# A change to a kernel

A Trainium2 kernel in Tile. Each change is traced through the code before it is run; then its result is given, and at the end why.

## The reference

~~~python
import math
import jax, jax.numpy as jnp
from jax import lax
import numpy as np
D_MODEL = 2048
BATCH = 1
SEQ = 256
DEPTH = 1
N_HEADS = 16
QK_NOPE_DIM = 128
ROPE_DIM = 64
V_HEAD_DIM = 128
Q_LORA_RANK = 512
KV_LORA_RANK = 512
MLA_WIDTH = N_HEADS * V_HEAD_DIM
CONV_WIDTH = D_MODEL
CONV_K = 3
ROPE_THETA = 10000.0
RMS_EPS = 1e-6
BLOCK_Q = 128
IN_SPLIT = [
    Q_LORA_RANK,
    KV_LORA_RANK,
    ROPE_DIM,
    MLA_WIDTH,
    CONV_WIDTH,
    CONV_WIDTH,
    CONV_WIDTH,
    CONV_WIDTH,
    D_MODEL,
    D_MODEL,
]
IN_TOTAL = sum(IN_SPLIT)
kernel_name = "hybrid_mla_shortconv_gated_merge"
def _rmsnorm(x, g):
    xf = x.astype(jnp.float32)
    r = lax.rsqrt(jnp.mean(xf * xf, axis=-1, keepdims=True) + RMS_EPS)
    return (xf * r * g.astype(jnp.float32)).astype(x.dtype)
def _rope_tables(positions):
    inv_freq = ROPE_THETA ** (-jnp.arange(0, ROPE_DIM, 2, dtype=jnp.float32) / ROPE_DIM)
    ang = positions.astype(jnp.float32)[..., None] * inv_freq
    return jnp.cos(ang), jnp.sin(ang)
def _apply_rope(x, cos, sin):
    xf = x.astype(jnp.float32)
    x1, x2 = jnp.split(xf, 2, axis=-1)
    out = jnp.concatenate([x1 * cos - x2 * sin, x1 * sin + x2 * cos], axis=-1)
    return out.astype(x.dtype)
def _causal_mla_attention(q_nope, q_rope, k_nope, k_rope, v):
    b, s, h, _ = q_nope.shape
    nb = s // BLOCK_Q
    scale = 1.0 / math.sqrt(QK_NOPE_DIM + ROPE_DIM)
    qn_blocks = q_nope.reshape(b, nb, BLOCK_Q, h, QK_NOPE_DIM).transpose(1, 0, 2, 3, 4)
    qr_blocks = q_rope.reshape(b, nb, BLOCK_Q, h, ROPE_DIM).transpose(1, 0, 2, 3, 4)
    key_pos = jnp.arange(s, dtype=jnp.int32)
    def one_block(args):
        qn, qr, blk = args
        sc = (jnp.einsum('bqhd,bkhd->bhqk', qn, k_nope)
              + jnp.einsum('bqhr,bkr->bhqk', qr, k_rope)).astype(jnp.float32) * scale
        q_pos = blk * BLOCK_Q + jnp.arange(BLOCK_Q, dtype=jnp.int32)
        mask = key_pos[None, :] <= q_pos[:, None]
        sc = jnp.where(mask[None, None], sc, -jnp.inf)
        p = jax.nn.softmax(sc, axis=-1).astype(v.dtype)
        return jnp.einsum('bhqk,bkhd->bqhd', p, v)
    out = lax.map(one_block, (qn_blocks, qr_blocks, jnp.arange(nb, dtype=jnp.int32)))
    return out.transpose(1, 0, 2, 3, 4).reshape(b, s, h, V_HEAD_DIM)
def setup_inputs(seed: int = 0) -> dict:
    key = jax.random.key(seed)
    ks = jax.random.split(key, 16)
    f32 = jnp.float32
    def w(k, shape, fan_in):
        return jax.random.normal(k, shape, f32) * (fan_in ** -0.5)
    def gain(k, n):
        return 1.0 + 0.02 * jax.random.normal(k, (n,), f32)
    x = jax.random.normal(ks[0], (BATCH, SEQ, D_MODEL), f32)
    start = jax.random.randint(ks[1], (BATCH, 1), 0, 1024, dtype=jnp.int32)
    positions = start + jnp.arange(SEQ, dtype=jnp.int32)[None, :]
    return {
        "x": x,
        "positions": positions,
        "pre_norm_g": gain(ks[2], D_MODEL),
        "w_in": w(ks[3], (D_MODEL, IN_TOTAL), D_MODEL),
        "q_a_norm_g": gain(ks[4], Q_LORA_RANK),
        "w_q_b": w(ks[5], (Q_LORA_RANK, N_HEADS * (QK_NOPE_DIM + ROPE_DIM)), Q_LORA_RANK),
        "kv_a_norm_g": gain(ks[6], KV_LORA_RANK),
        "w_kv_b": w(ks[7], (KV_LORA_RANK, N_HEADS * (QK_NOPE_DIM + V_HEAD_DIM)), KV_LORA_RANK),
        "conv_w": w(ks[8], (CONV_K, CONV_WIDTH), CONV_K),
        "w_o_mla": w(ks[9], (MLA_WIDTH, D_MODEL), MLA_WIDTH),
        "w_o_conv": w(ks[10], (CONV_WIDTH, D_MODEL), CONV_WIDTH),
        "w_out": w(ks[11], (D_MODEL, D_MODEL), D_MODEL),
        "post_norm_g": gain(ks[12], D_MODEL),
    }
def reference(x, positions, pre_norm_g, w_in, q_a_norm_g, w_q_b, kv_a_norm_g, w_kv_b,
              conv_w, w_o_mla, w_o_conv, w_out, post_norm_g):
    b, s, _ = x.shape
    cos, sin = _rope_tables(positions)
    for _layer in range(DEPTH):
        h = _rmsnorm(x, pre_norm_g)
        proj = jnp.einsum('bsd,de->bse', h, w_in)
        cuts = [int(c) for c in np.cumsum(IN_SPLIT)[:-1]]
        (q_a, c_kv, k_rope, z_mla, c_in, b_gate, c_gate, z_conv,
         g_mla, g_conv) = jnp.split(proj, cuts, axis=-1)
        q = jnp.einsum('bsr,re->bse', _rmsnorm(q_a, q_a_norm_g), w_q_b)
        q = q.reshape(b, s, N_HEADS, QK_NOPE_DIM + ROPE_DIM)
        q_nope, q_rope = q[..., :QK_NOPE_DIM], q[..., QK_NOPE_DIM:]
        kv = jnp.einsum('bsr,re->bse', _rmsnorm(c_kv, kv_a_norm_g), w_kv_b)
        kv = kv.reshape(b, s, N_HEADS, QK_NOPE_DIM + V_HEAD_DIM)
        k_nope, v = kv[..., :QK_NOPE_DIM], kv[..., QK_NOPE_DIM:]
        q_rope = _apply_rope(q_rope, cos[:, :, None, :], sin[:, :, None, :])
        k_rope = _apply_rope(k_rope, cos, sin)
        attn = _causal_mla_attention(q_nope, q_rope, k_nope, k_rope, v)
        attn = attn.reshape(b, s, MLA_WIDTH) * jax.nn.silu(z_mla)
        y_mla = jnp.einsum('bse,ed->bsd', attn, w_o_mla)
        u = c_gate * c_in
        u_pad = jnp.pad(u, ((0, 0), (CONV_K - 1, 0), (0, 0)))
        conv = sum(conv_w[k] * u_pad[:, k:k + s] for k in range(CONV_K))
        y_conv = jnp.einsum('bse,ed->bsd', b_gate * conv * jax.nn.silu(z_conv), w_o_conv)
        merged = jax.nn.sigmoid(g_mla) * y_mla + jax.nn.sigmoid(g_conv) * y_conv
        out = jnp.einsum('bsd,de->bse', merged, w_out)
        x = x + _rmsnorm(out, post_norm_g)
    return x
_drawn_inputs = setup_inputs
def setup_inputs(seed=0):
    import zlib
    import numpy as np
    out = dict(_drawn_inputs(seed))
    spreads = {}
    factors = {'q_a_norm_g': 8.0, 'kv_a_norm_g': 8.0, 'post_norm_g': 4.103}
    for name, (base, spread) in spreads.items():
        noise = np.random.default_rng([zlib.crc32(name.encode()), seed]).standard_normal(out[name].shape)
        drawn = base * np.exp(spread * noise) if base else spread * noise
        out[name] = __import__('jax').numpy.asarray(drawn.astype(out[name].dtype))
    for name, factor in factors.items():
        out[name] = (out[name] * factor).astype(out[name].dtype)
    return out
~~~

## The kernel

This version passes the check below. Parts that the changes do not touch are left out, as marked.

~~~python
import math
from contextlib import ExitStack
import numpy as np
import concourse.bass as bass
import concourse.tile as tile
from concourse import mybir
from concourse._compat import with_exitstack
from concourse.masks import make_causal_mask, make_identity
F32 = mybir.dt.float32
F32R = mybir.dt.float32r
I32 = mybir.dt.int32
AF = mybir.ActivationFunctionType
ALU = mybir.AluOpType
PSUM = bass.MemoryType.PSUM
P = 128
S = 256
NT = S // P
D = 2048
KD = D // P
H = 16
# ... lines 21 to 23 left out
R = 512
# ... lines 25 to 27 left out
HV = 4
# ... lines 29 to 32 left out
UNIT = 2048
LINE = 32
HALF = UNIT // 2
SQ = S // 4
XW = S + R
PV = {}
# ... lines 39 to 53 left out
    for _ in range(n):
# ... lines 55 to 65 left out
def tile_layer(ctx: ExitStack, tc: tile.TileContext, xw, w0, xb, x, pos, pvec, post_g, wc, wz, wcv, wkr, wqk, wqr, wv, cwr, wsq, xf, out):
# ... lines 67 to 69 left out
    const = ctx.enter_context(tc.tile_pool(name="const", bufs=1))
# ... lines 71 to 77 left out
    wpool = ctx.enter_context(tc.tile_pool(name="wpool", bufs=1))
# ... lines 79 to 81 left out
    def add(ap, width=UNIT):
# ... lines 83 to 94 left out
    order = []
# ... lines 96 to 104 left out
        elif i in ("a", "r", "v"):
# ... lines 106 to 118 left out
    def load_raw(i):
# ... lines 120 to 125 left out
        elif i in (1, 2):
            pieces = [(j * XW, (j + 1) * XW, xb[2 * i - 1 + j]) for j in range(2)]
        elif i in u_first:
# ... lines 129 to 140 left out
    def split_unit(i):
        t, w = raws.pop(i), plan[i][1]
        parts = []
        if i == u_kr:
            t = t[:, :w].rearrange("p (k c) -> p k c", k=KD)
            for h in range(2):
                both = wpool.tile([P, HALF], F32R, name=f"whi{i}_{h}", tag="whi", bufs=5)
                both = both[:, :].rearrange("p (k j c) -> p k j c", k=KD // 2, j=2)
                ks = slice(h * KD // 2, (h + 1) * KD // 2)
                split_act(both[:, :, 0], both[:, :, 1], t[:, ks])
                parts.append(both.rearrange("p k j c -> p k (j c)"))
            splits[i] = parts
# ... lines 153 to 162 left out
        for h in range(0, w, HALF):
            n = min(HALF, w - h)
            if u_out[3, 0] <= i < u_out[3, 3]:
                both = spool.tile([P, 2, HALF], F32R, name=f"whl{i}_{h}", tag=LAST[len(last_parts)], bufs=1)
                last_parts.append(both)
                hi, lo = both[:, 0, :], both[:, 1, :]
            else:
                hi = wpool.tile([P, HALF], F32R, name=f"whi{i}_{h}", tag="whi", bufs=5)
                lo = wpool.tile([P, HALF], F32R, name=f"wlo{i}_{h}", tag="wlo", bufs=5)
            split_act(hi[:, :n], lo[:, :n], t[:, h : h + n], i in (u_head[0][1], *u_first, *u_d[0][2][:2]), i in (u_grp["r", 0], u_grp["v", 0], u_head[0][0]))
            parts.append((hi, lo))
        splits[i] = parts
# ... lines 175 to 187 left out
    def pieces(parts):
        def piece(j, n):
            o = j * n
            h, o = o // HALF, o % HALF
            return parts[h][0][:, o : o + n], parts[h][1][:, o : o + n]
# ... lines 193 to 200 left out
    def products(items, **kw):
        for ps, (ah, al), (bh, _), first, _ in items:
            matmul(ps, ah, bh, start=first, stop=False, **kw)
            matmul(ps, al, bh, start=False, stop=False, **kw)
        for ps, (ah, _), (_, bl), _, last in items:
            matmul(ps, ah, bl, start=False, stop=last, **kw)
    def first_parts(blocks):
        for ps, w, both, first, _ in blocks:
            matmul(ps[:, :], w[0], both, start=first, stop=False)
    def second_parts(blocks):
        for ps, w, both, _, last in blocks:
            matmul(ps[:, :S], w[1], both[:, :S], start=False, stop=last)
    def split_act(hi, lo, src, keep=False, later=False):
        a = nc.scalar.activation(hi, src, AF.Copy)
        b = nc.vector.tensor_tensor(lo, src, hi.bitcast(F32), op=ALU.subtract)
        if keep:
            tc.keep_in_program_order(a)
        if keep or later:
            tc.keep_in_program_order(b)
    pv = const.tile([P, -(-PV_N // LINE) * LINE + S], F32, name="pv")
    nc.scalar.dma_start(out=pv[:, :], in_=pvec)
    x_first = pv[:, -(-PV_N // LINE) * LINE :]
    def col(name, k=0):
        o, _ = PV[name]
        return pv[:, o + k : o + k + 1]
    const.tile([P, P], F32, name="place")
    mhalf = const.tile([P, 1], F32, name="mhalf")
    nc.gpsimd.memset(mhalf[:, :], -0.5)
    hpi = const.tile([P, 1], F32, name="hpi")
    nc.gpsimd.memset(hpi[:, :], math.pi / 2)
    warm = const.tile([P, 1], F32, name="warm")
    nc.scalar.activation(warm[:, :], mhalf[:, :], AF.Sigmoid)
    idle = bank("idle", tag="st", bufs=1)
    one = nc.const_aps.tensor(1.0, [P, P], F32)
# ... lines 235 to 242 stand in the diff
    r_col, r_sq = r_both[:, :NT], r_both[:, NT : 2 * NT]
    main = ctx.enter_context(ExitStack())
    hp = main.enter_context(tc.tile_pool(name="hp", bufs=1, reuse_waits="tile"))
    def both_tile(n, i):
        return hp.tile([P, 4, 2 * S], F32R, name=f"{n}_both{i}", tag=f"both{i}", bufs=1)
    class Both:
        def __init__(self, n):
            self.tiles = [both_tile(n, i) for i in range(4)]
        def __getitem__(self, key):
            p, k, s = key
            return self.tiles[k // 4][p, k % 4, s]
    x_both = Both("x")
    fstack = ctx.enter_context(ExitStack())
    fp = fstack.enter_context(tc.tile_pool(name="fp", bufs=1, side="right"))
    at_f = fp.tile([P, H, S], F32, name="at_f")
    cv_f = fp.tile([P, KD, S], F32, name="cv_f")
    bstack = ctx.enter_context(ExitStack())
    bp = bstack.enter_context(tc.tile_pool(name="bp", bufs=1, side="right"))
    estack = main.enter_context(ExitStack())
    early_pool = estack.enter_context(tc.tile_pool(name="early_pool", bufs=1))
    lstack = ctx.enter_context(ExitStack())
# ... lines 264 to 269 stand in the diff
    for o in (0, 2 * P):
        make_causal_mask(nc, mask[:, o : o + P], mask_val=MASKED)
    lat_f = {n: at_f[:, 4 * i : 4 * i + 4, :].rearrange("p (t k) s -> p t (k s)", t=NT) for i, n in enumerate(("qa", "ckv"))}
    kr_f, kr_g = at_f[:, 8, :], at_f[:, 9, :]
    x_tok = cv_f[:, :, :].rearrange("p (t k) s -> p t (k s)", t=NT)
    n = 2 * XW // S
    for i, area in enumerate((cv_f[:, :n, :], cv_f[:, n : 2 * n, :], at_f[:, H - n :, :])):
        early[u_qa[3 + i]] = area.rearrange("p k s -> p (k s)")
    def temp(name, shape=(P, S), dt=F32, bufs=2, tag=None):
        tag, n = tag or name.rstrip("0123456789_"), shape[-1]
        if n % LINE == 0:
            return bp.tile(list(shape), dt, name=name, tag=tag, bufs=bufs)
        return bp.tile([P, -(-n // LINE) * LINE], dt, name=name, tag=tag, bufs=bufs)[:, :n]
    def turned(src, via, n, far=None, queue=nc.gpsimd):
        via = via[:, : P * n]
        v = via.rearrange("p (q k x) -> p q k x", q=4, k=n)
        nc.vector.transpose(v.rearrange("p q k x -> p k q x"), src)
        if far is None:
            far = dram.tile([P, P * n], F32, name="far", tag=f"far{n}", bufs=4)[:, :]
        def go():
            f = far.rearrange("(q y) (i m) -> i y q m", q=4, i=4)
            for i in range(4):
                m = via[32 * i : 32 * i + 32, :].rearrange("y (q m) -> y q m", q=4)
                tc.keep_in_program_order(queue.dma_start(out=f[i], in_=m))
        def come(dst):
            tc.keep_in_program_order(queue.dma_start(out=dst, in_=far))
        return go, come
# ... lines 297 to 300 left out
    def split_scaled(dst, src, k):
        if k < 3:
            a = nc.vector.tensor_scalar(dst[:, k, :S], src, col("pre_g", k), None, op0=ALU.mult)
# ... lines 304 to 306 left out
        tc.keep_in_program_order(
            nc.vector.scalar_tensor_tensor(
                dst[:, k, S:], src, col("pre_g", k), dst[:, k, :S].bitcast(F32), op0=ALU.mult, op1=ALU.subtract
            )
        )
    def squares(name, chunks):
        ss = temp(f"ss_{name}", (P, NT), tag="rms_s")
        for t, (src, junk) in enumerate(chunks):
# ... lines 315 to 322 left out
    def input_norm():
        ss = squares("x", [(x_tok[:, t, :], x_tok[:, t, :]) for t in range(NT)])
        v = temp("v_x", (P, NT), tag="rms_v")
        nc.vector.tensor_scalar(v[:, :], ss[:, :], 1.0 / D, EPS, op0=ALU.mult, op1=ALU.add)
        inverse_root(r_col[:, :], v[:, :])
        nc.vector.tensor_tensor(r_sq[:, :], r_col[:, :], r_col[:, :], op=ALU.mult)
        rt = temp("r_turned", (P, LINE), bufs=1)
        temp("pad_n", (P, S - LINE), bufs=1)
# ... lines 331 to 340 left out
    def whole(dst, ps):
        t = temp("half")
        nc.scalar.activation(t[:, :], ps[:, S:], AF.Copy)
        nc.vector.tensor_tensor(dst, ps[:, :S], t[:, :], op=ALU.add)
    def rows(dst):
        tc.keep_in_program_order(nc.vector.tensor_tensor(dst, dst, r_x[:, :], op=ALU.mult))
    for n, shape, bufs in (("qn_hi", (P, HG, S), 1), ("qn_lo", (P, HG, S), 1), ("kn", (P, 2, HG, S), 1), ("qr", (P, HG, S), 2)):
        for i in range(bufs):
            temp(f"{n}_place{i}", shape, F32R, bufs, tag=n)
    for n in ("rp_a", "rp_b"):
        temp(f"{n}_place", bufs=1, tag=n)
    tables_pi = temp("ta_i", (P, SQ), I32, 1)
    def tables():
        pi = tables_pi
        y, n1, n2, r = (temp(f"ta_{n}", (P, SQ), bufs=1) for n in "ymnr")
        def scale(*a, **kw):
            tc.keep_in_program_order(nc.gpsimd.tensor_scalar(*a, **kw))
        def minus(*a):
            tc.keep_in_program_order(nc.gpsimd.tensor_tensor(*a, op=ALU.subtract))
        tc.keep_in_program_order(nc.gpsimd.tensor_copy(y[:, :], pi[:, :]))
        scale(r[:, :], y[:, :], col("freq"), None, op0=ALU.mult)
        def less(r, n, c):
            scale(y[:, :], n[:, :], c, None, op0=ALU.mult)
# ... lines 364 to 366 left out
        scale(y[:, :], r[:, :], inv, None, op0=ALU.mult)
        scale(n1[:, :], y[:, :], big, big, op0=ALU.add, op1=ALU.subtract)
        minus(n2[:, :], y[:, :], n1[:, :])
        scale(n2[:, :], n2[:, :], small, small, op0=ALU.add, op1=ALU.subtract)
        for w, c in TERMS:
            less(r, (n1, n2)[w], c)
        scale(n1[:, :], r[:, :], inv, small, op0=ALU.mult, op1=ALU.add)
        scale(n1[:, :], n1[:, :], small, None, op0=ALU.subtract)
# ... lines 375 to 397 left out
    def rope(src, dst, keep=False):
# ... lines 399 to 414 left out
    def latent_norm(name, pss, then=None):
# ... lines 416 to 425 left out
        for t in range(NT):
            nc.scalar.activation(f[:, t, :], pss[t][:, :], AF.Copy, scale=r[:, t : t + 1])
            go, _ = turned(f[:, t, :], temp("cw", (P, 512), bufs=2), 4, far[:, t * R : (t + 1) * R], nc.sync)
# ... lines 429 to 476 left out
    def pair(name, shape, bufs=1):
# ... lines 478 to 552 left out
    def softmax(h, sc, wide_sc, behind):
# ... lines 554 to 566 left out
        nb = temp("nb", (P, NT))
# ... lines 568 to 570 left out
        nc.vector.tensor_scalar(nb[:, :], mx[:, :], -SCALE, None, op0=ALU.mult)
# ... lines 572 to 578 left out
        for t in range(NT):
            o = slice(t * P, (2 * t + 1) * P)
            nc.vector.tensor_scalar(p[:, o], p[:, o], rs[:, t : t + 1], None, op0=ALU.mult)
        go, come = turned(p[:, :], temp("via", (P, 3 * P), bufs=1), 3)
        go()
        return p, lambda: come(p[:, :])
    def turn(p):
        pt = temp("pt", (P, 2, 3 * P), F32R, 1)
# ... lines 587 to 589 left out
    def values(h, pt):
# ... lines 591 to 594 left out
        both = o[:, :].rearrange("p (i q) -> p i q", i=2)
        mm = matmul
        mm(both, vv[0][:, 0, vs], pt[:, :, :S], start=True, stop=False)
# ... lines 598 to 600 left out
        mm(both[:, :, P:], vv[0][:, 1, vs], pt[:, :, S:], start=False, stop=True)
        at = at_t[:, h // HV, :, :].rearrange("p t (i k x) -> p t i k x", i=4, k=HV)[:, :, :, j, :]
        f = temp("f")
        whole(f[:, :], o)
        nc.vector.tensor_tensor(at, f[:, :].rearrange("p (t i x) -> p t i x", t=NT, i=4), at, op=ALU.mult)
# ... lines 606 to 611 left out
    far_at, far_cv, far_m = (
        [dram.tile([P, NT * 512], F32, name=f"far_{n}{g}") for g in range(4)] for n in ("at", "cv", "m")
# ... lines 614 to 621 left out
    def gates(v, i):
        if i == 0:
            z_ps["now"] = [bank(f"z{v}_{t}") for t in range(NT)]
        quarter(z_ps["now"], take(u_gate[v][i]), i)
    def gates_done(v):
        for t in range(NT):
            ps, g, r = z_ps["now"][t], at_t[:, v, t, :], r_col[:, t : t + 1]
            nc.scalar.activation(g, ps[:, :], AF.Sigmoid, scale=r)
            now = nc.vector.scalar_tensor_tensor(g, ps[:, :], r, g, op0=ALU.mult, op1=ALU.mult)
            if v == 0:
                tc.keep_in_program_order(now)
    def gates_turn(v, t):
        g = at_t[:, v, t, :]
        go, come = turned(g, temp("cw", (P, 512), bufs=2), 4)
        go()
        return lambda: come(g)
    cv_t = cv_f[:, :, :].rearrange("p (j t k) s -> p j t (k s)", j=4, t=NT)
    cv_ps = {}
    def channels(h, i):
        if i == 0:
            cv_ps["now"] = [bank(f"cv{h}_{t}", tag="cv", bufs=2) for t in range(NT)]
        quarter(cv_ps["now"], take(u_head[h][i]), i)
        if h == H - 2 and i in (0, 2):
            u = u_first[i // 2]
            tc.keep_in_program_order(nc.sync.dma_start(out=early[u][:, :], in_=plan[u][0]))
        if i == 3:
            if h == H - 1:
# ... lines 649 to 653 left out
    def channels_done(j, n):
        for t in range(NT):
            ps, r = cv_ps["now"][t], r_col[:, t : t + 1]
            w, u = cv_w[:, t, :], cv_t[:, j, t, :]
            if n == 0:
                nc.scalar.activation(u, ps[:, :], AF.Copy, scale=r)
            elif n == 1:
                nc.vector.scalar_tensor_tensor(u, ps[:, :], r, u, op0=ALU.mult, op1=ALU.mult)
            elif n == 2:
                nc.scalar.activation(w, ps[:, :], AF.Copy, scale=r)
            else:
                g = temp("cg", (P, 512), bufs=1)
                nc.scalar.activation(g[:, :], ps[:, :], AF.Sigmoid, scale=r)
                nc.vector.scalar_tensor_tensor(g[:, :], ps[:, :], r, g[:, :], op0=ALU.mult, op1=ALU.mult)
                nc.vector.tensor_tensor(w, w, g[:, :], op=ALU.mult)
    def channels_join(j, t):
        u, w = cv_t[:, j, t, :], cv_w[:, t, :]
        nc.vector.tensor_tensor(u, u, w, op=ALU.mult)
        via = temp("cw", (P, 512), bufs=2) if t else temp("mv2", (P, 512), bufs=1, tag="mv2x")
# ... lines 673 to 705 stand in the diff
    FORMS = ("11", "5", "6", "7", "22", "3", "12")
    far_form = {n: dram.tile([P, KH * 2 * P], F32, name=f"far_form{n}") for n in FORMS}
# ... lines 708 to 714 stand in the diff
                    nc.sync.dma_start(
                        out=area[:, i], in_=xf[i][:, c * kq * S : (c + 1) * kq * S].rearrange("p (k s) -> p k s", k=kq)
                    )
                )
            yield
            yield
            for i in range(2):
                for k in range(kq):
                    x = area[:, i, k, :]
                    nc.scalar.activation(x, x, AF.Copy, scale=col("pre_g", KH * i + kq * c + k))
            x = area[:, :, :, :].rearrange("p i k s -> p (i k) s")
            nc.vector.tensor_tensor(x, x, r_x[:, :].unsqueeze(1).to_broadcast([P, 2 * kq, S]), op=ALU.mult)
# ... lines 727 to 737 stand in the diff
                    nc.vector.tensor_tensor(lo, src, hi.bitcast(F32), op=ALU.subtract)
                else:
                    nc.vector.scalar_tensor_tensor(lo, src, sign, hi.bitcast(F32), op0=ALU.mult, op1=ALU.subtract)
                w = kq * 2 * P
                return lambda: tc.keep_in_program_order(
                    nc.sync.dma_start(
                        out=far_form[n][:, c * w : (c + 1) * w], in_=f[:, :, :, :].rearrange("p k j c -> p (k j c)").bitcast(F32)
                    )
# ... lines 746 to 753 stand in the diff
                if following:
                    tt(*following)
                yield
                go()
        while True:
            yield
    form, sums = {}, {}
    def bring_form(n):
        tc.keep_in_program_order(
            nc.sync.dma_start(
                out=form[n][:, :, :, :].rearrange("p k j c -> p (k j c)").bitcast(F32), in_=far_form[n][:, :]
# ... lines 765 to 767 left out
    tap, coming, ps_by_head = None, [], {}
    def arrive():
        coming.pop(0)()
    def score(h, later=False):
        made_here = scores(h)
        def rest():
            ps_by_head[h], come = made_here(later)
            coming.append(come)
        return rest if later else rest()
    def turned_unit(far, both, first, tag=None, queue=nc.sync):
        box = []
        def load():
            name = f"turned_{both.name}{first}"
# ... lines 781 to 784 left out
            for i, f in enumerate(far):
                tc.keep_in_program_order(queue.dma_start(out=t[:, i * 1024 : (i + 1) * 1024], in_=f[:, :]))
            box.append(t)
        def split(i):
            def go(keep=False):
                for t in range(NT):
                    o = i * 1024 + t * 512
                    split_turned(box[0][:, o : o + 512], both[first + i], t, keep)
            return go
        return [[load if i == 0 else None, split(i), None, None] for i in range(len(far))]
    def split_turned(src, both, t, keep=False):
        ts, lo = slice(t * P, (t + 1) * P), slice(t * P + S, (t + 1) * P + S)
        split_act(quarters(both[:, :, ts]), quarters(both[:, :, lo]), by_rows(src, 4), keep)
# ... lines 798 to 804 left out
            return list.__getitem__(self, i)
    at_b, cv_b = (Late(n, lambda i, n=n: both_tile(n, i)) for n in ("at", "cv"))
    at_u = [u for a, b in ((0, 2), (2, 3), (3, 4)) for u in turned_unit(far_at[a:b], at_b, a)]
    cv_u = [u for a, b in ((0, 2), (2, 4)) for u in turned_unit(far_cv[a:b], cv_b, a)]
    for h in range(H):
        v, at = divmod(h, HV)
# ... lines 811 to 820 stand in the diff
                if v == 0 and i == 0:
                    ckv_come()
                elif v == 0 and i == 1:
                    key_rope()
                elif v == 0 and i == 2:
                    latent_split("qa", qa, "q_g")
                elif v and i == 0:
                    arrive()
                elif v and i == 1:
                    pt = turn(ps_by_head.pop(h - 1))
                elif v and i == 2:
                    o = values(h - 1, pt)
                    next(o)
# ... lines 834 to 836 left out
                elif v and i == 3:
                    next(tap)
# ... lines 839 to 843 left out
        if h == 0:
            ahead(u_grp["r", 0])
            for i in first:
                finish_all(make(*i))
        if at == 2:
            score(h)
# ... lines 850 to 856 stand in the diff
        if at in (1, 3) and h < H - 1:
            arrive()
        if at == 0:
            coming.append(gates_turn(v, 0))
        channels(h, 1)
        if at == 0:
            arrive()
            coming.append(gates_turn(v, 1))
        else:
# ... lines 866 to 872 stand in the diff
        if h < H - 2:
            next(form_steps)
# ... lines 875 to 883 stand in the diff
        if at:
            steps.append(values(h - 1, pt))
        for g in steps:
            next(g)
        if not at:
            arrive()
            if v:
                coming.append(channels_join(v - 1, 0))
        ahead_by_one = at in (0, 2) and h < H - 2
        if ahead_by_one:
            rest = score(h + 1, later=True)
        finish_all(*steps[::-1])
        if h == H - 1:
# ... lines 897 to 900 left out
        if at == 2 and h < H - 2:
            next(tap)
        while len(coming) > ahead_by_one and h < H - 1:
            arrive()
        if h == H - 1:
# ... lines 906 to 920 stand in the diff
    wides = right.enter_context(tc.tile_pool(name="wides", bufs=1, side="right", reuse_waits="tile"))
    spool = right.enter_context(tc.tile_pool(name="spool", bufs=1, side="right", reuse_waits="tile"))
    LAST = ("f5", "f6", "rb0", "rc0", "rc1", "rb1")
    last_parts = []
    def form_tile(pool, n):
# ... lines 926 to 932 left out
    form["5"] = form_tile(spool, "5")
    first_sums("rb")
    for n in ("3", "12"):
        form[n] = form_tile(spool, n)
    first_sums("rc")
    for n in ("6", "7", "22"):
        form[n] = form_tile(spool, n)
    def wide(name, tag, bufs=1):
        return wides.tile([P, 512], F32, name=name, tag=tag, bufs=bufs)
    kept = {}
    def keep(key, t):
        kept[key] = dram.tile([P, 512], F32, name="kept_" + "_".join(map(str, key)))
        tc.keep_in_program_order(nc.sync.dma_start(out=kept[key][:, :], in_=t[:, :]))
    def again(key, t):
        tc.keep_in_program_order(nc.gpsimd.dma_start(out=t[:, :], in_=kept[key][:, :]))
    seq, pending, now = [], {}, [0]
    def later(n, fn):
        pending.setdefault(now[0] + n, []).append(fn)
    def unit(load=None, split=None, mm=None, after=None):
        seq.append([load, split, mm, after])
    def plain(i, pss, both, kk, after=None):
# ... lines 954 to 962 left out
        def mm(w):
            if kk == 0:
                pss.extend(bank(f"sq{i}_{t}") for t in range(NT))
            products([
                (
                    pss[t][:, :], [both(k)[:, o + t * P : o + (t + 1) * P] for o in (0, S)], w(k - 4 * kk, 512),
# ... lines 969 to 973 left out
    def block(c, n, both, afters, last):
        pss = []
        out = []
        for kk in range(4):
            plain(u_d[c][n][kk], pss, both, kk, (lambda: last(pss)) if kk == 3 else afters.get(kk))
            out.append(seq.pop())
# ... lines 980 to 985 left out
    def branch_block(c, both, n, combine):
        sums_of[n, c] = []
        def last(pss):
            for t in range(NT):
                sums_of[n, c].append(pss[t])
                meet((n, c), t, combine)
        return block(c, n, lambda k: both[k // 4][:, k % 4, :], {}, last)
    def weigh(nc_, t):
# ... lines 994 to 1005 stand in the diff
        if (c, t) not in fetched:
            fetch()
# ... lines 1008 to 1015 stand in the diff
        banks, raw, res = {}, {}, {}
        def load(b, k, tag):
            def go():
                t = sums.pop((tag, k % 2)) if (tag, k % 2) in sums else sum_tile(f"b{i}_{b}_{k}", tag, k % 2)
                tc.keep_in_program_order(nc.sync.dma_start(out=t[:, :], in_=wsq[n, c + b, k]))
                raw[b, k] = t
            return go
        def add_by_transfer(dst, b, k):
            tc.keep_in_program_order(nc.gpsimd.dma_start(out=dst[:, :], in_=wsq[n, c + b, k], accum_op=ALU.add))
        def split(name, u, src, plus, then):
            def go():
# ... lines 1027 to 1030 left out
                if plus:
                    nc.vector.tensor_tensor(t[:, :], t[:, :], raw[plus][:, :], op=ALU.add)
                out = []
                for h in range(2):
                    hi = wpool.tile([P, HALF], F32R, name=f"shi{i}_{name}{u}_{h}", tag="whi", bufs=5)
                    lo = wpool.tile([P, HALF], F32R, name=f"slo{i}_{name}{u}_{h}", tag="wlo", bufs=5)
                    split_act(hi[:, :], lo[:, :], t[:, h * HALF : (h + 1) * HALF])
                    out.append((hi, lo))
# ... lines 1039 to 1041 left out
            return go
        def mm(b, f, u, first, last):
            tag, bufs = {"X": ("st", 1), "Z": ("cv", 2), "Y": ("o", 1)}[b]
            def go(w):
                if first and u == 0:
                    banks[b] = bank(f"s{b}{i}", tag=tag, bufs=bufs)
                products(
                    [
                        (
                            banks[b][:, :], (form[f][:, k, 0, :], form[f][:, k, 1, :]), w(k - 4 * u, 512),
# ... lines 1052 to 1057 left out
            return go
        def gate_tile(name):
            return wide(f"s{name}{i}", "abcd"[("abcd".index(name) - i) % 4])
# ... lines 1061 to 1063 left out
        def plus(name, b):
            nc.vector.tensor_tensor(res[name][:, :], res[name][:, :], banks[b][:, :], op=ALU.add)
# ... lines 1066 to 1070 left out
        def done_c():
            copy("c", "X")
            later(1, lambda: plus("c", "Z"))
            later(2, lambda: gate("c", 1, 1, -1.0))
# ... lines 1075 to 1077 left out
        def done_z():
            plus("b", "Z")
            later(1, lambda: gate("b", 1, 0, -1.0))
        def done_y():
            plus("a", "Y")
            later(1, lambda: gate("a", 0, 0, 1.0))
        by_transfer = i % 2 == 1
        items = [
# ... lines 1086 to 1088 left out
            ("V7", (1, 0), None, None, "7", "X", False, False, done_c),
# ... lines 1090 to 1094 left out
        for name, (nb, k), p, then, f, b, first, last, after in items:
# ... lines 1096 to 1105 left out
    ORDER = ("Q1", "V5", "V6", "V7", "V3", "V4", "Q2")
# ... lines 1107 to 1113 left out
    s0, s1, s2, s3 = (paired(i, *a) for i, a in enumerate(((0, 0, weigh), (0, 2, weigh), (1, 0, merge), (1, 2, merge))))
    M_TAGS = ("f7", "f3", "f22", "f12")
    m_b = Late("m", lambda i: spool.tile([P, 4, 2 * S], F32R, name=f"m_both{i}", tag=M_TAGS[i], bufs=1))
    m_load = [turned_unit(far_m[a:b], m_b, a, tag, nc.gpsimd) for a, b, tag in ((0, 2, "rc0"), (2, 3, "rc1"), (3, 4, "rb1"))]
    interleave(s0, {
        "Q1": p[0][:2], "V5": at_u[2:3] + p[0][2:3] + at_u[3:] + p[0][3:],
        "V6": p[1][:1], "V7": p[1][1:2], "V3": p[1][2:3], "V4": p[1][3:],
    })
    interleave(s1, {"Q1": p[2][:2], "V5": p[2][2:], "V7": p[3][:1], "V3": p[3][1:2], "V4": p[3][2:3], "Q2": p[3][3:]})
    interleave(s2, {
        "Q1": cv_u[:1] + v[0][:1] + cv_u[1:2] + v[0][1:2], "V5": cv_u[2:3] + v[0][2:3] + cv_u[3:] + v[0][3:], "V7": v[1][:1], "V3": v[1][1:2], "V4": v[1][2:3], "Q2": v[1][3:],
    })
    interleave(s3, {"Q1": v[2][:2], "V5": v[2][2:], "V7": v[3][:1], "V3": v[3][1:2]})
    seq.extend(v[3][2:])
    def also(u, fn):
        old = u[3]
        u[3] = lambda: (old and old(), fn())
    for u, m in ((s3["V7"][1], 0), (v[3][3], 1)):
        also(u, m_load[m][0][0])
    also(s3["V4"][0], m_load[0][0][1])
# ... lines 1134 to 1141 stand in the diff
        area = spool.tile([P, UNIT], F32, name="m3_area", tag="f6", bufs=1)
        for t in range(NT):
            fetched[3, t] = area[:, 512 * t : 512 * (t + 1)]
            again(("m", 3, t), fetched[3, t])
    also(s3["V7"][1], last_fetches)
    done["end"] = len(plan)
    pos = {id(u): i for i, u in enumerate(seq)}
# ... lines 1149 to 1151 left out
    for i, u in enumerate(raw_units):
        loads.append((at_split(u), at_split(raw_units[i - 3]) + 1 if i > 2 else -1, u[0]))
    for i in range(len(raw_units), len(raw_units) + 3):
        loads.append((len(seq) + i, at_split(raw_units[i - 3]) + 1, lambda: (load_raw(done["raw"]), done.update(raw=done["raw"] + 1))))
    sets = (s0, s1, s2, s3)
    AHEAD = 8
    for i, q in enumerate(sets):
        for name, b, k, tag, freed in (
            ("Q1", 0, 0, "rt", "V4"), ("V5", 1, 0, "rb", "Q2"), ("V6", 1, 2, "rc", "V3"),
            ("Q2" if i % 2 else "V4", 0, 2, "rb", "V7"),
        ):
            for u in range(2):
# ... lines 1164 to 1166 left out
                by = q if freed == "V7" else sets[i - 1] if i else None
                free = max(at_split(by[freed][u]) + 1, need - AHEAD) if by else -1
                loads.append((min(need, at_split(q["V5"][1]) + 1) if free < 0 else need, free, q["load"](b, k + u, tag)))
    for name, n in (("V5", "5"), ("V6", "6"), ("V7", "7"), ("V3", "3"), ("V4", "22"), ("Q2", "12")):
        need = pos[id(s0[name][0])]
        loads.append((need - 1, need - AHEAD, lambda n=n: bring_form(n)))
# ... lines 1173 to 1193 left out
            seq[j][3]()
    for n in sorted(pending):
        for fn in pending.pop(n):
            fn()
    for l in loads:
        l[2]()
    assert not pending
    assert not wanted and not fetched
    last_m = m_load[2][0]
    def out_products(pss, w, kk, ts=range(NT)):
        products([
            (
                pss[t][:, :], [m_b[kk][:, k4, o + t * P : o + (t + 1) * P] for o in (0, S)], w(k4, 512),
                kk == 0 and k4 == 0, kk == 3 and k4 == 3,
            )
            for t in ts for k4 in range(4)
        ])
    pss = [[bank(f"out{c}_{t}") for t in range(NT)] for c in range(2)]
    for i, (c, kk) in enumerate(out_order[:4]):
# ... lines 1213 to 1215 left out
        elif i == 2:
            m_load[1][0][1]()
        out_products(pss[c], w, kk)
    main.close()
    op = ctx.enter_context(tc.tile_pool(name="op", bufs=1))
# ... lines 1221 to 1224 left out
    def out_block(c, t, ps):
        cs = slice(512 * c, 512 * c + 512)
        junk = op.tile([P, 512], F32, name=f"junk{c}_{t}", tag="junk", bufs=2)
# ... lines 1228 to 1230 left out
        og_now = nc.vector.tensor_tensor(og[:, t, cs], ps[:, :], gb[:, cs], op=ALU.mult)
# ... lines 1232 to 1239 left out
    def normed(t, a, b, rr):
        cs = slice(a, b)
        r = nc.vector.scalar_tensor_tensor(
            og[:, t, cs], og[:, t, cs], rr[:, 0:1], xr[:, t, cs], op0=ALU.mult, op1=ALU.add
# ... lines 1244 to 1246 left out
        tc.keep_in_program_order(nc.sync.dma_start(out=out[t * P : (t + 1) * P, a:b], in_=src))
# ... lines 1248 to 1252 left out
    def finish_by_two(t, ps):
        fins = [bank(f"fin{i}", tag=tag, bufs=1)[:, :S] for i, tag in enumerate(("st", "o"))]
        cuts = [(512 + S * i, 512 + S * (i + 1)) for i in range(2)]
        for fin, (a, b) in zip(fins, cuts):
# ... lines 1257 to 1261 left out
        for i, (fin, (a, b)) in enumerate(zip(fins, cuts)):
# ... lines 1263 to 1268 left out
        tc.keep_in_program_order(nc.vector.tensor_tensor(og[:, t, cs], ps[:, :], gb[:, cs], op=ALU.mult))
# ... lines 1270 to 1272 left out
    for i, (c, kk) in enumerate(out_order[4:6]):
# ... lines 1274 to 1277 left out
    tc.keep_in_program_order(nc.sync.dma_start(out=xr[:, :, :], in_=x))
    for c in range(3):
        if c == 2:
            pss.append([bank(f"out{c}_{t}") for t in range(NT)])
# ... lines 1282 to 1286 left out
    nc.vector.tensor_scalar(part[:, :], part[:, :], 1.0 / D, EPS, op0=ALU.mult, op1=ALU.add)
    pss = [bank(f"out3_{t}") for t in range(NT)]
    for t in range(NT):
        for kk in range(4):
            if t == 0:
                last.append(take(u_out[3, kk]))
# ... lines 1293 to 1302 left out
def kernel(x, positions, pre_norm_g, w_in, q_a_norm_g, w_q_b, kv_a_norm_g, w_kv_b,
# ... lines 1304 to 1360 left out
    for name, a in arrays.items():
        ins[f"{name}_dram"] = a
        args.append(
            nc.dram_tensor(f"{name}_dram", a.shape, mybir.dt.from_np(a.dtype), kind="ExternalInput").ap()
        )
    args.append(nc.dram_tensor("out_dram", (S, D), F32, kind="ExternalOutput").ap())
# ... lines 1367 to 1370 left out
~~~

## The check

Each version is built for the chip and then run in the instruction-level simulator with its race detector on. The run must end, and the outputs must be finite and agree with the reference within bounds. A version can fail by a data race, a semaphore race, a deadlock, NaN or inf, wrong values, a read of memory that it has not written, or a refusal by the build. The simulator fills memory that was never written with NaN and refuses most reads of bytes that still belong to an earlier tile. Tile gives a tile its slot at its first write; tiles of one tag take their slots in the order in which the code first writes them, while other ready work may be reordered; a deadlock over slots is found when the kernel is built. The race detector takes semaphore waits and drains, with what follows from them, as order. Queue order serves between TensorE's matmuls and transposes, except in the row-tile case below; on another engine it does not order a compute instruction's write after an earlier compute instruction's read, whatever the distance. It also counts as data races, when nothing orders them, two engines on one PSUM bank and 32-partition quadrant, reads included; two matmuls from different row tiles of one tiling mode into one bank and quadrant; and two Pool instructions in which different Q7 cores both read or both write the same 16 partitions, the cores being counted from each operand's start partition. A wait on an engine's compute instruction covers its earlier compute instructions. Most reads of SBUF or PSUM bytes last written under another tensor's name are refused, padding included.

## Change 1, to the kernel above

~~~diff
--- before.py
+++ after.py
@@ -235,8 +235,6 @@
     for _ in range(8):
         matmul(idle[:, :P], one, one, start=True, stop=True)
     const.tile([P, LINE - 8 + 112 + P], F32, name="const_pad")
-    cos_t = const.tile([P, S], F32, name="cos_t")
-    sin_t = const.tile([P, S], F32, name="sin_t")
     r_x = const.tile([P, S], F32, name="r_x")
     r_both = const.tile([P, LINE], F32, name="r_both")
     nc.gpsimd.memset(r_both[:, :], 0.0)
@@ -264,6 +262,8 @@
     lp = lstack.enter_context(tc.tile_pool(name="lp", bufs=1, side="right"))
     qa = lp.tile([P, KR, 2 * S], F32R, name="qa")
     ckv = lp.tile([P, KR, 2 * S], F32R, name="ckv")
+    cos_t = bp.tile([P, S], F32, name="cos_t")
+    sin_t = bp.tile([P, S], F32, name="sin_t")
     kr = bp.tile([P, 2, S], F32R, name="kr")
     mask = bp.tile([P, 3 * P], F32, name="mask")
     nc.gpsimd.memset(mask[:, :], 0.0)
@@ -673,33 +673,39 @@
         go, _ = turned(u, via, 4, far_cv[j][:, 512 * t : 512 * (t + 1)])
         go()
         return lambda: None
-    def taps(j, t):
-        u, parts = cv_t[:, j, t, :], []
+    def taps(j, ts, tiles=None):
         def bring(dst, src):
             tc.keep_in_program_order(nc.gpsimd.dma_start(out=dst, in_=src))
-        for d in (1, 2):
-            m = temp(f"mv{d}", (P, 512), bufs=1, tag=f"mv{d}x")
-            if t:
-                bring(m[:d, :], cv_t[P - d :, j, 0, :])
-            else:
-                tc.keep_in_program_order(nc.gpsimd.memset(m[:d, :], 0.0))
-            bring(m[d:, :], u[: P - d, :])
-            parts.append(m[:, :])
         def tap(d):
             cw = temp("cw", (P, 512), bufs=2)
             bring(cw[:, :], cwr[2 - d : 3 - d, 512 * j : 512 * (j + 1)].to_broadcast([P, 512]))
             return cw
         def join(dst, a, b, op):
             tc.keep_in_program_order(nc.vector.tensor_tensor(dst, a, b, op=op))
+        both = []
+        for i, t in enumerate(ts):
+            u, parts = cv_t[:, j, t, :], []
+            for d in (1, 2):
+                m = tiles and tiles[i]
+                m = m[d - 1] if m else temp(f"mv{d}", (P, 512), bufs=1, tag=f"mv{d}x")
+                if t:
+                    bring(m[:d, :], cv_t[P - d :, j, 0, :])
+                else:
+                    tc.keep_in_program_order(nc.gpsimd.memset(m[:d, :], 0.0))
+                bring(m[d:, :], u[: P - d, :])
+                parts.append(m[:, :])
+            both.append((u, parts))
         cws = [tap(d) for d in (1, 2)]
         yield
-        for a, cw in zip(parts, cws):
-            join(a, a, cw[:, :], ALU.mult)
-        join(parts[0], parts[0], parts[1], ALU.add)
+        for u, parts in both:
+            for a, cw in zip(parts, cws):
+                join(a, a, cw[:, :], ALU.mult)
+            join(parts[0], parts[0], parts[1], ALU.add)
         cw = tap(0)
         yield
-        join(u, u, cw[:, :], ALU.mult)
-        join(u, u, parts[0], ALU.add)
+        for u, parts in both:
+            join(u, u, cw[:, :], ALU.mult)
+            join(u, u, parts[0], ALU.add)
         yield
     cv_w = bp.tile([P, NT, 512], F32, name="cv_w")
     KH = KD // 2
@@ -708,7 +714,7 @@
     def make_forms():
         kq = 2
         area = early_pool.tile([P, 2, kq, S], F32, name="x_area")
-        sums_4 = [early_pool.tile([P, kq, P], F32, name=f"form_sum{i}") for i in range(4)]
+        sums_2 = [early_pool.tile([P, kq, P], F32, name=f"form_sum{i}") for i in range(2)]
         for c in range(KH // kq):
             for i in range(2):
                 tc.keep_in_program_order(
@@ -727,11 +733,11 @@
             yield
             a11, a21 = area[:, 0, :, :P], area[:, 0, :, P:]
             a12, a22 = area[:, 1, :, :P], area[:, 1, :, P:]
-            u, w, f7, f3 = (f[:, :, :] for f in sums_4)
+            u, w = (f[:, :, :] for f in sums_2)
             def tt(o, a, b, op):
                 nc.vector.tensor_tensor(o, a, b, op=op)
             def part(n, src, sign=1.0):
-                f = early_pool.tile([P, kq, 2, P], F32R, name=f"form{n}_{c}", tag="form", bufs=2)
+                f = early_pool.tile([P, kq, 2, P], F32R, name=f"form{n}_{c}", tag="form", bufs=3)
                 hi, lo = f[:, :, 0, :], f[:, :, 1, :]
                 nc.scalar.activation(hi, src, AF.Copy, scale=sign)
                 if sign == 1.0:
@@ -746,8 +752,8 @@
                 )
             todo = (
                 ("11", a11, 1.0, None), ("22", a22, 1.0, None), ("12", a12, 1.0, (u, a22, a21, ALU.subtract)),
-                ("5", u, 1.0, (w, u, a11, ALU.add)), ("6", w, -1.0, (f7, a11, a21, ALU.subtract)),
-                ("7", f7, 1.0, (f3, w, a12, ALU.subtract)), ("3", f3, 1.0, None),
+                ("5", u, 1.0, (w, u, a11, ALU.add)), ("6", w, -1.0, (u, a11, a21, ALU.subtract)),
+                ("7", u, 1.0, (w, w, a12, ALU.subtract)), ("3", w, 1.0, None),
             )
             for n, src, sign, following in todo:
                 go = part(n, src, sign)
@@ -811,10 +817,14 @@
         if h == H - 2:
             estack.close()
             lstack.close()
+            mstack = ctx.enter_context(ExitStack())
             fleft = main.enter_context(tc.tile_pool(name="fleft", bufs=1, reuse_waits="tile"))
             form["11"] = fleft.tile([P, KH, 2, P], F32R, name="form_11", tag="f11", bufs=1)
             for u in range(2):
                 early[u_first[u]] = sums["rt", u] = fleft.tile([P, UNIT], F32, name=f"first_rt{u}", tag=f"rt{u}", bufs=1)
+            mvp = mstack.enter_context(tc.tile_pool(name="mvp", bufs=1))
+            tap = taps(3, (1, 0), [[mvp.tile([P, 512], F32, name=f"mv_{d}") for d in (1, 2)], None])
+            next(tap)
         if at == 0:
             for i in range(4):
                 gates(v, i)
@@ -850,7 +860,7 @@
         channels(h, 0)
         if h < H - 2:
             next(form_steps)
-        if v and at == 0 or h >= H - 2:
+        if v and at == 0 or h == H - 1:
             next(tap)
         if h == 0:
             score(h)
@@ -866,7 +876,7 @@
             pt = turn(ps_by_head.pop(h - 1))
         if h == H - 2:
             score(h + 1)
-        if at == 2 or h == H - 1:
+        if at == 2:
             next(tap)
         if at == 2:
             arrive()
@@ -875,9 +885,6 @@
         channels(h, 2)
         if h < H - 2:
             next(form_steps)
-        elif h == H - 2:
-            tap = taps(3, 0)
-            next(tap)
         if h == H - 1:
             bring_form("11")
         steps = [make(*i, *([at == 3] if i[0] == "a" else [])) for i in made[h]]
@@ -906,15 +913,16 @@
             finish_all(values(h, pt))
         if at == 3:
             coming.append(channels_join(v, 1))
-        if at == 1:
-            tap = taps(v, 1)
+        if at == 1 and h < H - 3:
+            tap = taps(v, (1,))
             next(tap)
         elif at == 3 and h + 1 < H:
-            tap = taps(v, 0)
+            tap = taps(v, (0,))
             next(tap)
     coming.append(channels_join(3, 0))
     while coming:
         arrive()
+    mstack.close()
     bstack.close()
     fstack.close()
     right = ctx.enter_context(ExitStack())
@@ -994,12 +1002,12 @@
         n, c = nc_
         g = gate_of[n, c, t]
         nc.vector.tensor_tensor(g[:, :], sums_of[n, c][t][:, :], g[:, :], op=ALU.mult)
-        later(1, lambda: keep(("m", c, t), g))
+        later(4, lambda: keep(("m", c, t), g))
     fetched, wanted = {}, []
     def fetch():
         if wanted:
             c, t = wanted.pop(0)
-            fetched[c, t] = wide(f"m{c}_{t}", "y", 2)
+            fetched[c, t] = wide(f"m{c}_{t}", "y", 3)
             again(("m", c, t), fetched[c, t])
     def merge(nc_, t):
         n, c = nc_
@@ -1008,8 +1016,8 @@
         g, m = gate_of[n, c, t], fetched.pop((c, t))
         nc.vector.tensor_tensor(g[:, :], sums_of[n, c][t][:, :], g[:, :], op=ALU.mult)
         nc.vector.tensor_tensor(m[:, :], m[:, :], g[:, :], op=ALU.add)
-        go, _ = turned(m[:, :], g[:, :], 4, far_m[c][:, 512 * t : 512 * (t + 1)], nc.sync)
-        later(1, go)
+        go, _ = turned(m[:, :], g[:, :], 4, far_m[c][:, 512 * t : 512 * (t + 1)], nc.gpsimd if c == 3 else nc.sync)
+        later(0 if c == 3 else 4 if c < 2 else 3, go)
         later(1, fetch)
     sums_of, gate_of = {}, {}
     def paired(i, n, c, combine):
@@ -1134,8 +1142,8 @@
     also(s3["V4"][1], m_load[0][1][1])
     def first_fetches(order):
         wanted.extend(order)
-        fetch()
-        fetch()
+        for _ in range(min(3, len(order))):
+            fetch()
     also(s2["V6"][1], lambda: first_fetches([(0, 1), (0, 0), (1, 0), (1, 1)]))
     also(s3["V6"][1], lambda: first_fetches([(2, 1), (2, 0)]))
     def last_fetches():
~~~

### Trace

1. Hunks, in order.
- `cos_t` and `sin_t`, each [128,256] F32, move from `const` to `bp`.
- `taps(j, t)` becomes `taps(j, ts, tiles)`: all shifts are brought first, then all products, then all sums. Tags `mv1x`, `mv2x`, `cw`.
- `make_forms`: two sum tiles in place of four; tag `form` goes from 2 to 3 slots.
- At h = 14 a pool `mvp` opens with two [128,512] tiles and `taps(3, (1, 0), ...)` starts.
- Three conditions on `next(tap)` change and the old `taps(3, 0)` start goes.
- The h = 13 start goes, and `mstack.close()` is added.
- `weigh` keeps after 4 ticks, and tag `y` gets 3 slots.
- `merge` issues its `go` after 0, 4 or 3 ticks, on gpsimd for c = 3.
- `first_fetches` fetches up to three.

2. Space. `const` loses 2 x 1024 = 2048 B and `bp` gains 2048 B. `early_pool` (shown tiles): before, 4096 + 4 x 1024 + 2 x 2048 = 12288 B; after, 4096 + 2 x 1024 + 3 x 2048 = 12288 B. At h = 14, `early_pool` and `lp` go (12288 + 2 x 8192 = 28672 B). In come `fleft` (8192 + 2 x 8192 = 24576 B) and `mvp` (4096 B), 28672 B again. The third `y` slot is 2048 B, equal to what `const` gave up. The sums agree.

3. Are `cos_t` and `sin_t` used outside `bp`'s life? `bp` lives until `bstack.close()` after the head loop; the printed uses (tables, rope) belong to the loop and its preparation. The bodies of `rope` and the end of `tables` are left out. Nothing printed reads them afterwards.

4. Does each tap generator get its three `next` calls? Group v = 1: `taps(1, (1,))` at the end of h = 5, then h = 6 calls `if at == 2: next(tap)` and `if at == 2 and h < H - 2`. `taps(1, (0,))` starts at the end of h = 7; h = 8 advances it at gate i = 3 and after `channels(h, 0)`. Last group: h = 13 is excluded by `h < H - 3`. h = 14 starts it and advances it at `if at == 2`; h = 15 gives the third call by `h == H - 1`. `channels_join(3, 1)` is appended only at the end of h = 15. The count closes.

5. Data in the joined taps. For t = 1 the pieces are `cv_t[126:,3,0]` or `[127:,3,0]` and `u[:P - d]`; for t = 0, zeros and its own shifted u. The u of group 3 is complete after n = 1, the channels of h = 13. Both tiles' shifts precede every `join(u, u, ...)`, so no tap sees a changed u. Rows :d and d: cover all 128 rows of each `mv`. `tiles[1]` is None, so t = 0 takes `mv1x` and `mv2x`, while t = 1 uses `mv_1` and `mv_2`. The names are distinct, as with `form_sum{i}`, which were live together in a pool of one buffer.

6. Can tag `cw` (2 slots) lock? Two are held from the start of h = 14 to the second call; the third weight is brought after both products have read them. `gates_turn` and `channels_join(…, 1)`, the other printed users, fall at `at == 0` and at the end of h = 15. No later `cw` is needed for an earlier one to be freed.

7. `make_forms` reuse. u holds form 12's difference a22-a21; the following operation `(u, a22, a21, SUBTRACT)` precedes part "5". Part "5" reads u, then w = u + a11, part "6" reads w, and only the operation after "6" overwrites u with a11 - a21. After part "7" has read u, w becomes w - a12; w's reads by "6" were traced earlier. An elementwise in-place subtract on VectorE has the same order for input and output. Tile orders the overwrites; the values are the same.

8. Fetches. s2 wants four: three at once in three `y` slots, the fourth by `later(1, fetch)`. s3 wants two, and `min(3, 2)` keeps `wanted.pop(0)` guarded. Kept tiles for c = 0 and 1 come from s0, whose `keep` four ticks late is far ahead of s2's V6.

9. Delay of `go` for c < 2. The last merges of s2 fall at v[1][3], paired with Q2. `far_m[0]` and `far_m[1]` are first read by `m_load[0]` at `s3["V7"][1]`, past Q1, V5 and V6 with four extra units: well over four ticks.

10. Delay of `go` for c = 3: zero. Its merge is run by the `last` of v[3][3], the final unit of `seq`; the entry under the current tick can be emptied by `for n in sorted(pending)`. `far_m[3]` is read by `last_m`, taken after that drain. This one is written before it is read.

11. Delay of `go` for c = 2: three ticks. The reader is `m_load[1]`, `far_m[2:3]`, hooked by `for u, m in ((s3["V7"][1], 0), (v[3][3], 1))`, so its DMA is traced at v[3][3]. When do the gates for c = 2 come? `done_z` gives `gate("b", 1, 0, -1.0)` and `done_y` gives `gate("a", 0, 0, 1.0)`, each one tick after its bank. The names and forms ("22" for V4, "12" for Q2) put `done_y` at Q2 and the gate for t = 1 at V4, and `ORDER` ends `"V3", "V4", "Q2"`. Neither has extras in s3's dictionary, and `seq.extend(v[3][2:])` follows.

12. Ticks, with V4[0] = k: V4[1] = k+1, Q2[0] = k+2, Q2[1] = k+3, v[3][2] = k+4, v[3][3] = k+5. Tile t = 1 merges at k+1 and goes at k+4. Tile t = 0 merges at k+4 and goes at k+7. The load is traced at k+5. Swapping V4 and Q2 only swaps the halves. With the old delay of 1 the second `go` fell at k+5, just in time if a tick's pending work precedes its hook. Now k+7 lies beyond the last unit and is emitted only in the final drain.

13. Tile orders by traced accesses: a read traced before the write becomes the earlier access. The load of `f[:, :]` from `far_m[2]` then covers 512 columns of t = 0 that nothing has written. The lines that run `pending`, `interleave` and `items` are left out, so the tick arithmetic rests on the names above.

14. Weighing. Taps, forms, space and fetches close. The riskiest place is `later(0 if c == 3 else 4 if c < 2 else 3, go)` against the load at v[3][3]. If one tick is one unit, `far_m[2]` should be read before its second half is written, on every schedule. The forecast is a read of unwritten DRAM, with a pass possible if the hidden loop counts ticks otherwise.

Verdict before the run: it reads memory that it has not written, or goes out of bounds (chance of passing: 45 in 100).

### Result

The version produced NaN or inf.

~~~text
NonfiniteError: far_m2_650 has 65536 nan elements, 50%
~~~

## Trying a fix

Steps 11 to 13 found this. The name far_m2 is c = 2, and 65536 elements are 128 x 512, the 50% that one token half occupies. Its go after three ticks likely follows the load. The repair must issue both halves before that load.

~~~diff
--- before.py
+++ after.py
@@ -1018,5 +1018,5 @@
         nc.vector.tensor_tensor(m[:, :], m[:, :], g[:, :], op=ALU.add)
         go, _ = turned(m[:, :], g[:, :], 4, far_m[c][:, 512 * t : 512 * (t + 1)], nc.gpsimd if c == 3 else nc.sync)
-        later(0 if c == 3 else 4 if c < 2 else 3, go)
+        later(0 if c == 3 else 4 if c < 2 else 1, go)
         later(1, fetch)
     sums_of, gate_of = {}, {}
~~~

One tick is the delay with which the passing kernel issued c = 2, so both halves should be written before `m_load[1]` reads them. The longer delays for c < 2 and the final drain for c = 3 also leave their writes ahead of their reads. No tile or slot changes, so the space totals stay. What could remain is a race or wrong values at another changed place, such as the joined taps, that the NaN stopped the run from showing. Chance of passing: 85 in 100.

The patched version passed the check.

The run confirms that a delay of one tick puts both halves ahead of the load; the patched version was not run on a chip. The patch cures the fault and gives up the two extra ticks for c = 2. Moving the load hooked at `(v[3][3], 1)` to after the drain would be the other place. The ticks themselves rest on left-out lines, and no run tested the other hunks alone.

## Why change 1 failed

Tile makes a load wait only for writes traced before it. A write traced afterwards becomes the later access, and no semaphore then holds the load back for it. In the passing kernel `later(1, go)` kept the last write ahead of a reader whose place, `(v[3][3], 1)`, is fixed. A chip would be harmed by the longer delay: the load would take stale DRAM into the product (not run).

The trace in hindsight. Steps 11 to 13 decided it. The verdict's class was not the reported one: it named a read of unwritten memory, and the run reported NaN. Step 11's places at V4 and Q2 and step 12's ticks rested on the left-out `items` and `interleave` lines; the runs settle that one half is late with three ticks and neither with one, not which half it is. Step 11 also counts `done_z` among the gates of c = 2 without support: if the first number of `gate("b", 1, 0, -1.0)` is the column offset, as `b` is in `wsq[n, c + b, k]`, that gate belongs to c = 3, and the one for t = 1 of c = 2 comes from a line left out.

Step 3 is false in "the printed uses (tables, rope)": no printed line uses `cos_t` or `sin_t` beyond their tile lines. Step 6 is false in "the other printed users": `latent_norm` also takes `temp("cw", (P, 512), bufs=2)`, and `channels_join(v, 1)` is called at the end of every head with `at == 3`, not only h = 15. Step 1 is false in "then all products, then all sums": the second stage of `taps` also adds the two parts, and the third multiplies u before its sum. Step 8 is false in that `min(3, 2)` guards `wanted.pop(0)`: `fetch` does that itself with `if wanted:`.

To carry over. When a change lengthens a `later` delay on a write, recount for every block that it delays whether the write is still traced before each load that reads it, above all a load hooked to a fixed unit; Tile orders only by the accesses as traced.
